# A change to a kernel

A Trainium2 kernel in raw Bass. Each change is traced through the code before it is run; then its result is given, and at the end why.

## The inputs

From the reference program:

~~~python
D_MODEL = 2048
BATCH = 1
SEQ = 256
DEPTH = 2
GRID_W = 64
D_MIX = D_MODEL
N_MIXERS = 4
D_GROUP = D_MIX // N_MIXERS
HEAD_DIM = 64
N_NA_HEADS = D_GROUP // HEAD_DIM
N_RET_HEADS = D_GROUP // HEAD_DIM
N_FFT_GROUPS = 4
FFT_GROUP_DIM = D_GROUP // N_FFT_GROUPS
NA_KH_MAX = 8
NA_KW = 16
RET_CHUNK = 128
CONV_WIDTH = 31
ROPE_BASE = 10000.0
EPS = 1e-6
N_IN_PIECES = 13
D_IN = N_IN_PIECES * D_GROUP
CTX_LEN = 256
N_MIXERS_2 = 2
N_POOL_LAYERS = (DEPTH + N_MIXERS_2 - 1) // N_MIXERS_2
N_MLA_LAYERS = DEPTH // N_MIXERS_2
POOL_WIDTH = D_MODEL
POOL_GROUPS = 4
POOL_GROUP_DIM = POOL_WIDTH // POOL_GROUPS
POOL_WINDOWS = (2, 4, 8, 16)
MLA_HEADS = 16
Q_LORA_RANK = 512
KV_LORA_RANK = 512
QK_NOPE_DIM = 128
QK_ROPE_DIM = 64
V_HEAD_DIM = 128
MLA_WIDTH = MLA_HEADS * V_HEAD_DIM
MLA_IN_WIDTH = Q_LORA_RANK + KV_LORA_RANK + QK_ROPE_DIM + MLA_WIDTH
MLA_SCALE = (QK_NOPE_DIM + QK_ROPE_DIM) ** -0.5
Q_BLOCK = 128
NORM_EPS = 1e-6
_drawn_inputs = setup_inputs
def setup_inputs(seed=0):
    out = dict(first_inputs(seed))
    for name, value in second_inputs(seed + 1).items():
        if name != "x":
            out[name + "_2"] = value
    return out
def setup_inputs(seed=0):
    import zlib
    import numpy as np
    out = dict(_drawn_inputs(seed))
    spreads = {}
    factors = {'norm_g': 8.0,
     'b_ada': 5.537,
     'na_rel_bias': 8.0,
     'conv_b': 8.0,
     'conv_ln_g': 8.0,
     'conv_ln_b': 8.0,
     'final_g': 29.602,
     'ada_b_2': 11.691,
     'pool_b_grp_2': 42.521,
     'mla_q_norm_2': 10.513,
     'post_norm_2': 3.232,
     'pool_scale_2': 4.172,
     'mla_kv_norm_2': 3.258}
    for name, (base, spread) in spreads.items():
        noise = np.random.default_rng([zlib.crc32(name.encode()), seed]).standard_normal(out[name].shape)
        drawn = base * np.exp(spread * noise) if base else spread * noise
        out[name] = __import__('jax').numpy.asarray(drawn.astype(out[name].dtype))
    for name, factor in factors.items():
        out[name] = (out[name] * factor).astype(out[name].dtype)
    return out
~~~

## The kernel

This version passes the check below. Parts that the changes do not touch are left out, as marked.

~~~python
import concourse.bass as bass
from concourse import mybir
from contextlib import ExitStack
import numpy as np
F = mybir.dt.float32
R = mybir.dt.float32r
ACT = mybir.ActivationFunctionType
ALU = mybir.AluOpType
AX = mybir.AxisListType
D = 2048
NKT = 16
EPS = 1e-6
MASKED = -1.0e30
MLA_SCALE = (128 + 64) ** -0.5
WINDOWS = (2, 4, 8, 16)
PIECES = ["f_x", "f_g", "na_q", "na_k", "na_v", "na_g", "r_q", "r_k", "r_v", "r_g",
# ... lines 17 to 22 stand in the diff
def _const_columns():
    at = 0
    for name, n in [("ident", 128), ("ones", 128), ("cc", 256), ("dist_f", 384), ("dist_b", 384),
# ... lines 26 to 30 left out
NCONST = _const_columns()
def constants():
    k = np.zeros((128, NCONST), np.float64)
    def put(name, a):
        lo, hi = CONST_COLS[name]
        k[:, lo:hi] = np.asarray(a).reshape(128, hi - lo)
# ... lines 37 to 100 left out
    gate = t[:, :, :, 2].reshape(8, 2, 128, 2, 2, 512).transpose(3, 0, 2, 1, 4, 5)
# ... lines 102 to 108 left out
PARAM_COLS = {}
def _param_columns():
    at = 0
    for name, n in [("norm_g", 32), ("conv", 272), ("logit", 32), ("final_g", 16), ("pre", 32), ("post", 32),
                    ("b_grp", 16), ("p_scale", 16), ("q_norm", 4), ("kv_norm", 4), ("c", 48)]:
        PARAM_COLS[name] = (at, at + n)
        at += n
    return at
NPARAM = _param_columns()
# ... lines 118 to 132 left out
    parts = {"norm_g": cols(i["norm_g"]), "conv": conv, "logit": np.broadcast_to(logit, (128, 32)),
             "final_g": cols(i["final_g"]), "pre": cols(i["pre_norm_2"]), "post": cols(i["post_norm_2"]),
             "b_grp": cols(i["pool_b_grp_2"]), "p_scale": cols(i["pool_scale_2"]),
             "q_norm": cols(i["mla_q_norm_2"]), "kv_norm": cols(i["mla_kv_norm_2"]), "c": c}
# ... lines 137 to 158 left out
class Token:
    def __init__(self, sem, value=None, due=0.0):
        self.sem, self.value, self.hit, self.due = sem, value, False, due
def flat(after):
    for t in after:
        if t is None:
            continue
        if isinstance(t, (list, tuple)):
            yield from flat(t)
        else:
            yield t
class Queue:
    def __init__(self, sem):
        self.sem, self.ops, self.last, self.t = sem, [], None, 0.0
    def do(self, fn, after=(), cost=0.1):
        after = list(flat(after))
        for t in after:
            t.hit = True
            self.t = max(self.t, t.due + 0.06)
        self.t += cost
        tok = Token(self.sem, None, self.t)
        self.ops.append((fn, after, tok))
        self.last = tok
        return tok
    def number(self):
        n = 0
        for _, _, tok in self.ops:
# ... lines 186 to 188 left out
    def play(self, e):
        seen = {}
        for fn, after, tok in self.ops:
            need = {}
            for t in after:
                need[t.sem.name] = max(need.get(t.sem.name, (0, t.sem)), (t.value, t.sem), key=lambda p: p[0])
            for name, (v, sem) in need.items():
                if seen.get(name, 0) < v:
                    e.wait_ge(sem, v)
                    seen[name] = v
            ins = fn(e)
            if tok.hit and tok.sem is self.sem:
                ins.then_inc(self.sem, 1)
class Slots:
    def __init__(self, places):
        self.free = [(p, []) for p in places]
    def take(self):
        return self.free.pop(0)
    def put(self, place, toks):
        self.free.append((place, list(flat([toks]))))
# ... lines 209 to 212 left out
def weave(main, ada, over):
    res, k = [], 0
    for n, u in enumerate(main):
        res.append(u)
        want = len(ada) if n + 1 >= over else len(ada) * (n + 1) // over
        res += ada[k:want]
        k = max(k, want)
    return res
def program(nc, io, out, upto=None):
    ctx = ExitStack()
    with ctx:
        def sb(name, shape, dt, c=ctx):
            return c.enter_context(nc.sbuf_tensor("s_" + name, shape, dt))
        def sem(name):
            return ctx.enter_context(nc.semaphore("m_" + name))
        NR, NH = 4, 3
        KC = sb("const", [128, NCONST], F)
        PR = sb("params", [128, NPARAM], F)
# ... lines 231 to 233 left out
        E = [sb(f"E{i}", [128, 544], F) for i in range(4)]
        OG = [sb(f"og{i}", [128, 2, 256], F) for i in range(2)]
        GB1 = sb("gb1", [128, 512], F)
        CS = sb("cs", [128, 16, 3], F)
# ... lines 238 to 241 left out
        ST = sb("stat", [128, 16], F)
# ... lines 243 to 256 left out
        W, size = overlay(
# ... lines 258 to 261 left out
            [("cqT_h", [128, 4, 256], R), ("cqT_l", [128, 4, 256], R), ("ckT_h", [128, 4, 512], R),
             ("ckT_l", [128, 4, 512], R), ("cq", [128, 2, 512], F), ("ckv", [128, 4, 512], F),
             ("kr_h", [128, 512], R), ("kr_l", [128, 512], R), ("rope", [128, 640], F)],
            [("Y2", [128, 2, 2048], F), ("", [128, 2048], F)] +
            [(f"{n}{i}", [128, k], R) for i in range(2)
             for n, k in (("qn_h", 256), ("qn_l", 256), ("kn_h", 512), ("kn_l", 512))])
        sb("room_w", [128, size // 4], F)
# ... lines 269 to 275 stand in the diff
             ("qr_l", [128, 4, 256], R), ("Pm", [128, 2, 512], F), ("PT", [128, 4, 256], F)])
        Hh = sb("Hh", [128, 2, 16, 256], R)
        Hl = sb("Hl", [128, 2, 16, 256], R)
        ps = ctx.enter_context(nc.psum_tensor("ps", [128, 8, 512], F))
        pe, act, dve, pool, sp = (Queue(sem(n)) for n in ("pe", "act", "dve", "pool", "sp"))
        ring_sems = [sem(f"ring{i}") for i in range(NR)]
        loaded, bus, table = {}, [0.0], [None]
        def K(name, lo=0, hi=None):
            a, b = CONST_COLS[name]
            return KC[:, a + lo:(b if hi is None else a + hi)]
        def P(name, lo=0, hi=None):
            a, b = PARAM_COLS[name]
            return PR[:, a + lo:(b if hi is None else a + hi)]
        def size(ap):
# ... lines 290 to 296 stand in the diff
            passes = 1 if l.dtype == R else 4
            return pe.do(lambda e: e.matmul(o, l, r, start=first, stop=last, skip_group_check=True), after,
                         max(0.02, passes * size(r) * 0.00042 * (0.27 if size(l) < 4 else 1)))
        def mm3(o, l, r, first, last, *after):
            mm(o, l[0], r[0], first, False, *after)
            mm(o, l[0], r[1], False, False)
            return mm(o, l[1], r[0], False, last)
# ... lines 304 to 308 left out
        def tt(q, o, a, b, op, *after):
            return q.do(lambda e: e.tensor_tensor(o, a, b, op), after, vcost(q, o))
        def ts(q, o, a, s1, s2, op0, op1, *after):
            if op1 is None:
                return q.do(lambda e: e.tensor_scalar(o, a, s1, None, op0), after, vcost(q, o, 0.0007))
            return q.do(lambda e: e.tensor_scalar(o, a, s1, s2, op0, op1), after, vcost(q, o, 0.0007))
        def stt(q, o, a, s1, b, op0, op1, *after):
            return q.do(lambda e: e.scalar_tensor_tensor(out=o, in0=a, scalar=s1, in1=b, op0=op0, op1=op1), after,
                        vcost(q, o))
        def cp(q, o, a, *after):
            if q is act:
                return q.do(lambda e: e.activation(o, a, ACT.Copy), after, 0.1 + 0.00084 * size(o))
            return q.do(lambda e: e.tensor_copy(o, a), after, vcost(q, o))
        def fn(f, o, a, *after, **kw):
            cost = 0.1 + 0.00084 * size(o)
            if f not in (ACT.Copy, ACT.Square, ACT.Identity, table[0]):
                cost += 1.3
                table[0] = f
            return act.do(lambda e: e.activation(o, a, f, **kw), after, cost)
# ... lines 328 to 331 left out
        def split(h, l, v, *after):
            t = cp(act, h, v, *after)
            return tt(dve, l, v, h, ALU.subtract, t)
        main = Slots([0, 1, 2, 3])
        side = Slots([4, 5, 6])
        scratch = Slots([0, 1, 2, 3])
        og = Slots([0, 1])
        def pair(name, l=None):
            v = io[name] if l is None else io[name][l]
            order = [(c, i) for i in range(4) for c in range(2)] + [(c, i) for c in (2, 3) for i in range(4)]
# ... lines 342 to 350 stand in the diff
                for g in range(4):
# ... lines 352 to 358 stand in the diff
                u += [("w", io["mla_v"][g, 0])]
                if g % 2 == 0:
                    u += [("w", io["mla_rope"][g // 2])]
                u += [("w", io["mla_qk"][2 * g + i]) for i in range(2)]
# ... lines 363 to 373 stand in the diff
        units += a_units(3, (4,))[:3]
        units += weave(w_units(3), a_units(3, (4,))[3:] + a_units(3, (5,)), 16)
        st = dict(consumed_upto=0, dma=0, pos=0, half=0, split=0, loaded=[], raw_free=[[] for _ in range(NR)])
        halves = [(n, h) for n, u in enumerate(units) if u[0] == "w" for h in range(2)]
        hl = Slots(range(NH))
        ready = {}
        def more_loads():
            while st["dma"] < len(units) and st["dma"] - NR < st["consumed_upto"]:
                n = st["dma"]
                st["loaded"].append(load(sp, raw[n % NR][:, :], units[n][1], ring_sems[n % NR], st["raw_free"][n % NR]))
                st["dma"] += 1
        done_units = set()
        def unit_read(n, tok):
            st["raw_free"][n % NR] = [tok]
            done_units.add(n)
# ... lines 389 to 398 stand in the diff
                t = split(hi_s[i][:, :], lo_s[i][:, :], v, st["loaded"][n], free)
                ready[st["split"]] = (i, t)
                st["split"] += 1
# ... lines 402 to 408 stand in the diff
                s["wait"] = w - 1
                return w <= 0
            if dve.t > pe.t + SLACK or act.t > pe.t + SLACK:
# ... lines 412 to 417 left out
        def need_time(s):
            return max([pe.t] + [t.due for t in flat([s["wait"]])]) if s["wait"] != "dve" else dve.t
        def step(s):
            try:
                s["wait"] = next(s["gen"])
                s["wait"] = 0 if s["wait"] is None else s["wait"]
# ... lines 424 to 429 stand in the diff
                for s in [s for s in sides if not s["last"]]:
                    if is_due(s):
                        step(s)
                        went = went or s["wait"] != 0
                for s in [s for s in sides if s["last"]][:1]:
                    if is_due(s):
                        step(s)
        def lend(n):
            a, b = (side, main) if n > 0 else (main, side)
            for bank in (4, 5)[:abs(n)]:
                at = [f for f in a.free if f[0] == bank]
                assert at
                a.free.remove(at[0])
                b.free.append(at[0])
        def launch(name, gen, front=False, start=False, last=False):
            s = dict(name=name, gen=gen, wait=0, last=last)
            if front:
                sides.insert(0, s)
            else:
                sides.append(s)
            if start:
                step(s)
# ... lines 452 to 462 left out
        def pump_until(there):
            for _ in range(2000):
# ... lines 465 to 467 left out
                for s in list(sides):
# ... lines 469 to 471 left out
                    else:
                        waiting.append(s)
# ... lines 474 to 478 left out
        def prepared(h, k, can=lambda k: True):
            for j in range(k, min(k + AHEAD, NKT - 1) + 1, 2):
                if j == k or can(j):
                    pump_until(lambda: j in h)
# ... lines 483 to 490 stand in the diff
            i, t = ready.pop(k)
            return (hi_s[i], lo_s[i]), t, i
        def give_back(i, tok):
            hl.put(i, tok)
            more_splits()
        ada = dict(bank=[], rows=[], br=[])
        mod_ready, mod_read = {}, {0: [], 1: []}
        br_sem = sem("br")
        def load_bias(l, j, *after):
            load(sp, BR[0:2, :], io["b_ada"][l, j, 0:2], br_sem, *after)
            return load(sp, BR[32:34, :], io["b_ada"][l, j, 2:4], br_sem, *after)
        def ada_unit(n):
            _, _, l, j, u = units[n]
# ... lines 504 to 541 left out
        def chunk_a(stat, tiles, nk, need, evacs, hooks={}):
            banks = [[main.take() for _ in tiles] for _ in evacs]
            for u in range(nk // 4):
                for c, evac in enumerate(evacs):
                    for h in (2 * u, 2 * u + 1):
                        w, w_tok, slot = next_half()
                        last = []
                        for kt in (2 * h, 2 * h + 1):
                            for n, t in enumerate(tiles):
                                b, free = banks[c][n]
                                o = 512 * (kt % 2)
                                last.append(mm3(ps[:, b, :], stat(kt, t), [p[:, o:o + 512] for p in w], kt == 0,
                                                kt == nk - 1, w_tok, need(kt), free if kt == 0 else None))
                        give_back(slot, last[-1])
                        if (c, h) in hooks:
                            hooks[c, h](last[-1])
                        if h == nk // 2 - 1:
# ... lines 559 to 564 stand in the diff
                w, w_tok, slot = next_half()
                for j in range(8):
                    kt = 8 * part + j
                    last = mm3(shape(b), [p[:, 128 * j:128 * (j + 1)] for p in w], rhs(kt), kt == 0, kt == 15,
                               w_tok, need(kt), free if kt == 0 else None)
# ... lines 570 to 574 left out
        def b_half(jobs):
            w, w_tok, slot = next_half()
# ... lines 577 to 587 left out
        def sums(src, i, junk, *after):
            return fn(ACT.Square, junk, src, *after, accum_out=SS[:, i[0], i[1]:i[1] + 1])
        def inv_rms(tiles, parts, n, col, *after):
            k = len(tiles)
            t0, o = tiles[0], ST[:, col:col + k]
            if parts > 1:
                t = dve.do(lambda e: e.tensor_reduce(o, SS[:, t0:t0 + k, 0:parts], AX.X, ALU.add), after)
            else:
                t = cp(dve, o, SS[:, t0:t0 + k, 0], after)
            t = fn(ACT.Sqrt, o, o, t, bias=K("eps"), scale=1.0 / n)
            return recip(o, o, t)
# ... lines 599 to 619 left out
        def row_broadcast(dst, col_ap, reads, after, res, name):
# ... lines 621 to 626 left out
            t = mm(ps[:, b, :], K("ones"), E[n][:, 0:512], True, True, t, free)
            scratch.put(n, t)
            t = cp(act, dst, ps[:, b, :], t, reads)
            side.put(b, t)
# ... lines 631 to 648 stand in the diff
        t = tt(dve, a_, a_, x, ALU.max, t)
        te = fn(ACT.Exp, e_, a_, t, scale=-1.0)
        t = ts(dve, s_, e_, 2.0, None, ALU.add, None, te)
        t = recip(s_, s_, t)
        t = tt(dve, s_, s_, e_, ALU.mult, t)
# ... lines 654 to 664 left out
        YB, CT = W["YB"], W["CT"]
        W1, G, qT, kT, dec, nb, dft = (W[n] for n in ("W1", "G", "qT", "kT", "dec", "nb", "dft"))
        uT, PQ, acc, FX = HU["uT"], HU["PQ"], HU["acc"], HU["FX"]
        TQ, TK = three(W1[:, 0, 0:1024], 2), three(W1[:, 0, 1024:2048], 2)
        V0, V1 = three(W1[:, 1, 0:1024], 2), three(W1[:, 1, 1024:2048], 2)
        G0, G1 = G[:, 0], G[:, 1]
        dec_slots, nb_slots = Slots([0, 1]), Slots([0, 1])
        dft_sem, nb_sems = sem("dft"), [sem("nb0"), sem("nb1")]
        places = {n: [] for n in ("TQ", "TK", "V0", "V1", "G0", "G1", "qk", "uT", "PQ", "acc", "FX", "dft",
                                  "H0", "H1", "rn0", "rn1", "rn2", "X")}
        def own(*names):
            toks = [places[n] for n in names]
            assert None not in toks, names
            for n in names:
                places[n] = None
            return toks
        def give(name, *toks):
            places[name] = list(flat(toks))
# ... lines 683 to 685 left out
        def keep(dst, name, f=ACT.Copy):
            done, free = [], []
            def ev(i, o, t):
                if i == 0:
                    free[:] = own_when(name)
                done.append(fn(f, dst[:, i, :], o, t, free))
                return done[-1]
            return ev, done
        def rotate(dst, name):
            done, free = [], []
# ... lines 696 to 711 left out
        def pair_transposed(q_tok, k_tok):
            while places["qk"] is None:
                yield 1
            free, n, got = own("qk"), 0, []
# ... lines 716 to 753 left out
        def layer1(l, x_ready):
# ... lines 755 to 768 left out
            def stat(s):
                return lambda k, i: [p[:, s, k, 128 * i:128 * (i + 1)] for p in (Hh, Hl)]
            def piece(ev, hooks={}):
                chunk_a(stat(hT), [0, 1], NKT, need_h, [ev], hooks)
# ... lines 773 to 776 left out
            ev_a, a_tok = keep(TQ, "TQ")
            u_tok = []
            def ev_b(i, o, t):
                t = fn(ACT.Sigmoid, TK[:, i, :], o, t)
                u_tok.append(tt(dve, TQ[:, i, :], TQ[:, i, :], TK[:, i, :], ALU.mult, t, a_tok[i]))
                if i == 1:
                    launch("conv", conv(), last=True)
                return t
            def conv():
# ... lines 786 to 822 left out
                for b2 in range(2):
# ... lines 824 to 828 left out
                    for j in range(2):
                        ct = 2 * b2 + j
                        t = fn(ACT.Silu, acc[:, ct, :], ps[:, b, 256 * j:256 * (j + 1)], tp,
                               bias=cw(ct, 33), scale=cw(ct, 32))
                    side.put(b, t)
                    yield y_tok
                give("uT", tp)
# ... lines 836 to 845 stand in the diff
                piece(ev_v)
            ev, nq = keep(TQ, "TQ")
# ... lines 848 to 855 stand in the diff
                biases, mx_read = {}, {0: [], 1: []}
                def bias(h):
                    d, free = nb_slots.take()
                    t = load(sp, nb[:, d, :], io["na_bias"][l, h], nb_sems[d], free)
# ... lines 860 to 862 left out
                for pr in range(4):
# ... lines 864 to 916 left out
                    t = split(Hh[:, oT, pr, :], Hl[:, oT, pr, :], OG[n][:, 0, :], t, hfree)
                    og.put(n, t)
                    o_tok[pr] = t
                    yield t
                give("qk", pe.last)
# ... lines 922 to 929 stand in the diff
            piece(ev)
            ev, rg = keep(G1, "G1", ACT.Silu)
            piece(ev)
            def retention():
                qk = yield from pair_transposed(rq, rk)
# ... lines 935 to 982 left out
                for pr in range(4):
# ... lines 984 to 989 left out
                    fx = t
                    t = split(Hh[:, oT, 4 + pr, :], Hl[:, oT, 4 + pr, :], OG[n][:, 0, :], t, ofree)
                    og.put(n, t)
                    o_tok[4 + pr] = t
                give("G1", g)
# ... lines 995 to 1003 stand in the diff
                free, pq = own("PQ"), []
                for g in range(4):
                    b, bfree = side.take()
                    for i in range(2):
                        tp = mm(ps[:, b, :], FX[:, i, 128 * g:128 * (g + 1)], dft[:, i, :], i == 0, i == 1,
# ... lines 1009 to 1041 left out
                def ev(i, o, t):
                    o_done.append(tt(dve, dst[:, i, :], o, gate[:, i, :], ALU.mult, t, gate_tok, free))
                    return o_done[-1]
# ... lines 1045 to 1109 left out
        h2 = {0: {}, 1: {}}
        ctx_sem, spill_sem, reload_sem, ct_sem = sem("ctx"), sem("spill"), sem("reload"), sem("ct")
        def context_prep():
# ... lines 1113 to 1116 left out
            for i in range(2):
                t = load(sp, W1[:, i, :], io["ctx_in"][128 * i:128 * (i + 1), :], ctx_sem, free)
            yield t
            sq = []
# ... lines 1121 to 1127 left out
            xn = [ts(dve, W1[:, i, :], W1[:, i, :], ST[:, 2 + i:3 + i], None, ALU.mult, None, t) for i in range(2)]
# ... lines 1129 to 1137 left out
        def latent_prep(s, src, src_tok, l, k_after):
            M = MOD[l % 2]
            c = 1 - s
            return feature_major(
                src, lambda k: (Hh[:, s, k:k + 2, :], Hl[:, s, k:k + 2, :]),
                lambda k: M[:, 1, k, c:c + 1], lambda k: M[:, 0, k, c:c + 1],
                lambda k: [src_tok, k_after, mod_ready[l, k // 4]], h2[s].__setitem__)
        def layer2(x_tok):
# ... lines 1146 to 1153 left out
            t = tt(dve, S2, S2, ST[:, 0:2], ALU.mult, t)
            xn = [ts(dve, YB[:, 2048 * i:2048 * (i + 1)], YB[:, 4096 + 2048 * i:6144 + 2048 * i], ST[:, 4 + i:5 + i],
                     None, ALU.mult, None, t, places["TQ"]) for i in range(2)]
# ... lines 1157 to 1163 stand in the diff
                return [h2[0][k], h2[1][k]]
            PH, PL = XR["PH"], XR["PL"]
            for _ in range(4):
                scratch.take()
# ... lines 1168 to 1173 left out
            def pooled(g, i):
                w, slot = WINDOWS[g], i % 2
# ... lines 1176 to 1205 left out
                def ev(o, t):
                    t = fn(ACT.Silu, Yk[:, k], o, t, xn_read)
                    y_tok[k] = ts(pool, Yk[:, k], Yk[:, k], P("p_scale", k, k + 1), None, ALU.mult, None, t)
                    return t
                return ev
            def grp_ev(k):
                def ev(o, t):
                    yt_tok[k] = stt(dve, Yk[:, k], o, P("b_grp", k, k + 1), Yk[:, k], ALU.add, ALU.mult, t, y_tok[k])
                    return yt_tok[k]
                return ev
            def bank(b):
# ... lines 1217 to 1228 stand in the diff
                for half in range(2):
                    jobs = []
                    for i in (2 * half, 2 * half + 1):
                        jobs.append((lambda k: [three(PH[:, k, :], 2), three(PL[:, k, :], 2)], bank,
                                     lambda k: pt[k], grp_ev(4 * g + i)))
                    b_half(jobs)
                    if g == 3 and half == 0:
                        early = y_parts(range(12), yt_tok, h_read, Yk)
# ... lines 1237 to 1239 left out
            parts = {**early, **rest}
# ... lines 1241 to 1243 left out
            Y = YB[:, :].rearrange("p (t n) -> p t n", t=4)
            M = MOD[0]
            tiles = [(1, 0), (1, 1), (0, 0), (0, 1)]
            pump_until(lambda: (2, 5) in mod_ready)
            for i in range(2):
                reload = load(sp, X[:, i, :], out[128 * i:128 * (i + 1), :], reload_sem, grp_read, spill)
            ct0 = load(sp, CT[:, :], io["ctx_in"][0:128, :], ct_sem, pe.last)
# ... lines 1251 to 1263 stand in the diff
                    t = sums(o, (j, c), E[e][:, 0:512], t, efree)
                    scratch.put(e, t)
                    sq[j, c] = t
                    t = tt(dve, Y[:, j, 512 * c:512 * (c + 1)], o, GB2[s][:, :], ALU.mult, t, gb[s])
# ... lines 1268 to 1298 stand in the diff
                for i in range(2):
                    r = inv_rms([i], 4, D, 8 + i, [sq[i, c] for c in range(4)])
                    q = []
                    for c in range(4):
# ... lines 1303 to 1305 left out
                        e, efree = scratch.take()
                        q.append(sums(CT[:, v], (i, c), E[e][:, 0:512], t, efree))
                        scratch.put(e, q[-1])
                        yield "dve"
                    r = inv_rms([i], 4, D, 12 + i, q)
# ... lines 1311 to 1337 stand in the diff
            def low_rank(dst, sq, done, row):
                def ev(n, o, t):
                    done.append(fn(ACT.Copy, dst[:, n, :], o, t))
                    e, efree = scratch.take()
                    t = sums(o, (n, row), E[e][:, 0:512], t, efree)
                    scratch.put(e, t)
                    sq.append(t)
                    return t
                return ev
            cq_tok, cq_sq, ck_tok, ck_sq = [], [], [], []
            lat = [(1, 0), (1, 1)]
            keys = [(0, 0), (0, 1), (1, 0), (1, 1)]
            chunk_a(stat, lat, NKT, need_lat, [low_rank(cq, cq_sq, cq_tok, 4)])
            def normed(name, src, tok, sq, tiles, col, mul, dst, width, row):
# ... lines 1352 to 1359 left out
                for b2 in range(4 // per):
# ... lines 1361 to 1379 left out
                    for j in range(per):
                        done[name, k + j] = t
                    yield nt
            done = {}
            GX = X
# ... lines 1385 to 1391 stand in the diff
            gate_chunk(0)
            gate_chunk(1)
            pump_until(lambda: 15 in h2[0])
            launch("cq", normed("cq", cq, cq_tok, cq_sq, 2, 0, lambda k: P("q_norm", k, k + 1), cqT, 256, 4))
# ... lines 1396 to 1525 left out
                            def ev(o, t, i=i):
                                gen = turned(o, t, [p[:, i, :] for p in qr], qr_read)
                                gens.append((i, gen))
                                return next(gen)
# ... lines 1530 to 1539 left out
                        def ev(o, t):
                            t = split(dst[0][:, :], dst[1][:, :], o, t, scores_read[h % 2])
                            qk_tok.setdefault(h, []).append(t)
                            return t
# ... lines 1544 to 1553 left out
            Y = W["Y2"]
            M = MOD[1]
            GBs = [GB1, W["GB0"]]
            gb_read, sq, yg = {0: [dve.last], 1: [dve.last, pe.last]}, {}, {}
            def out_chunk(c):
                gb, b = {}, c % 2
# ... lines 1560 to 1562 left out
                def ev(n, o, t):
                    pump_until(lambda: "g" in gb)
                    e, efree = scratch.take()
                    t = sums(o, (n, c), E[e][:, 0:512], t, efree)
                    scratch.put(e, t)
                    sq[n, c] = t
                    t = tt(dve, Y[:, n, 512 * c:512 * (c + 1)], o, GBs[b][:, :], ALU.mult, t, gb["g"])
                    gb_read[b] = [t]
                    yg[n, c] = t
                    return t
                return ev, hook
            def o_stat(k, t):
                return [p[:, 0, k, 128 * t[1]:128 * (t[1] + 1)] for p in (Hh, Hl)]
# ... lines 1576 to 1582 stand in the diff
            for i in range(2):
                r = inv_rms([i], 4, D, 8 + i, [sq[i, c] for c in range(4)])
                t = stt(dve, X[:, i, :], Y[:, i, :], ST[:, 8 + i:9 + i], X[:, i, :], ALU.mult, ALU.add, r, yg[i, 3], reload)
                o_done = load(sp, out[128 * i:128 * (i + 1), :], X[:, i, :], spill_sem, t)
            sp.do(lambda e: None, [o_done])
        x_sums = []
        for i in range(2):
            for c in range(4):
                n, free = scratch.take()
                x_sums.append(sums(X[:, i, 512 * c:512 * (c + 1)], (i, c), E[n][:, 0:512], x_tok, free))
                scratch.put(n, x_sums[-1])
        x_tok = x_sums
        if upto is None or upto > 0:
            x_tok = layer1(0, x_tok)
# ... lines 1597 to 1607 stand in the diff
        @block.sync
        def _(e):
            sp.play(e)
        @block.scalar
        def _(e):
            act.play(e)
        @block.tensor
        def _(e):
            pe.play(e)
        @block.vector
        def _(e):
            dve.play(e)
        @block.gpsimd
        def _(e):
            pool.play(e)
def kernel(**inputs):
# ... lines 1624 to 1627 left out
    io = {n: nc.dram_tensor("in_" + n, a.shape, mybir.dt.from_np(a.dtype), kind="ExternalInput").ap()
# ... lines 1629 to 1633 left out
~~~

## The check

Each version is built for the chip and then run in the instruction-level simulator with its race detector on. The run must end, and the outputs must be finite and agree with the reference within bounds. A version can fail by a data race, a semaphore race, a deadlock, NaN or inf, wrong values, a read of memory that it has not written, or a refusal by the build. The simulator fills memory that was never written with NaN and refuses most reads of bytes that still belong to an earlier tile.

## Change 1, to the kernel above

~~~diff
--- before.py
+++ after.py
@@ -17,6 +17,7 @@
           "cv_a", "cv_b", "cv_g"]
 ORDER = ["cv_a", "cv_b", "na_v", "na_q", "na_k", "na_g", "r_v", "r_q", "r_k", "r_g",
          "f_x", "cv_g", "f_g"]
+EARLY_PIECES = ["cv_a", "cv_b", "na_v", "r_v", "f_x", "na_g"]
 OUT_ORDER = ["na", "ret", "cv", "fft"]
 CONCAT = ["fft", "na", "ret", "cv"]
 CONST_COLS = {}
@@ -269,7 +270,8 @@
         XR, size = overlay([("X", [128, 2, 2048], F)], [("PH", [128, 4, 512], R), ("PL", [128, 4, 512], R)])
         sb("room_x", [128, size // 4], F)
         HU, _ = overlay(
-            [("", [128, 6144], F), ("uT", [128, 4, 286], F)],
+            [("", [128, 4096], F), ("S0", [128, 2, 2, 512], F), ("uT", [128, 4, 286], F), ("", [128, 5000], F),
+             ("S1", [128, 2, 2, 512], F)],
             [("", [128, 6144], F), ("PQ", [128, 4, 512], F), ("", [128, 6144], F), ("acc", [128, 4, 256], F),
              ("FX", [128, 2, 512], F)],
             [("", [128, 4096], F), ("V", [128, 2, 4, 512], F), ("", [128, 4096], F), ("qr_h", [128, 4, 256], R),
@@ -290,7 +292,9 @@
             return int(np.prod(ap.shape[1:]))
         def load(q, dst, src, s, *after):
             loaded[s.name] = loaded.get(s.name, 0) + 16
+            last = q.last
             t = q.do(lambda e: e.dma_start(dst, src).then_inc(s, 16), after, 0.05)
+            q.last = last
             bus[0] = max(bus[0], t.due) + 128 * 4 * size(dst) / 360e3
             return Token(s, loaded[s.name], bus[0] + 2.0)
         def mm(o, l, r, first, last, *after):
@@ -342,9 +346,9 @@
             return [("w", v[c, i]) for c, i in order]
         def w_units(l):
             if l < 2:
-                u = [("w", io["w_in"][l, PIECES.index(p), i]) for p in ORDER for i in range(4)]
-                if l == 0:
-                    u[:12] = [("w", io["w_in"][l, PIECES.index(p), i]) for i in range(4) for p in ORDER[:3]]
+                early = EARLY_PIECES if l == 0 else []
+                u = [("w", io["w_in"][l, PIECES.index(p), i]) for i in range(4) for p in early]
+                u += [("w", io["w_in"][l, PIECES.index(p), i]) for p in ORDER if p not in early for i in range(4)]
                 return u + [("w", io["w_pw"][l, 0, 0]), ("w", io["w_fft"][l, 0, 0])] + pair("w_out", l)
             if l == 2:
                 u = []
@@ -352,7 +356,7 @@
                     u += [("w", io["pool_in"][4 * g + i]) for i in range(4)]
                     u += [("w", io["pool_in"][16 + 4 * g + i]) for i in range(4)]
                     u += [("w", io["pool_grp"][g])]
-                return u + [("w", io["pool_out"][c, i]) for c in range(4) for i in range(4)]
+                return u + [("w", io["pool_out"][c, i]) for c in (0, 1, 2, 3, 3) for i in range(4)]
             chunk = [[("w", io["mla_in"][c, i]) for i in range(4)] for c in range(6)]
             u = chunk[0] + chunk[2] + chunk[3] + chunk[1] + [("w", io["mla_kr"][0])] + chunk[4] + chunk[5]
             for g in range(4):
@@ -363,11 +367,15 @@
             return u + pair("mla_out")
         def a_units(l, jobs):
             return [("ada", io["w_ada"][l, j, u], l, j, u) for j in jobs for u in range(8)]
+        NEP, FIRST = len(EARLY_PIECES), ((3, 4, 5, 6, 7, 8, 8), (3, 4, 5, 6, 7, 8, 8), (3, 4, 5, 6, 7, 8, 8))
         first, m0 = [a_units(0, [j]) for j in range(4)], w_units(0)
         units = first[0]
         for j in range(1, 4):
-            units += first[j][:4] + m0[3 * j - 3:3 * j - 1] + first[j][4:6] + m0[3 * j - 1:3 * j] + first[j][6:]
-        units += weave(m0[9:], a_units(0, (4, 5)) + a_units(1, range(4)), 54) + a_units(1, (4,))[:3]
+            at = FIRST[j - 1]
+            units += first[j][:at[0]]
+            for i in range(NEP):
+                units += [m0[NEP * (j - 1) + i]] + first[j][at[i]:at[i + 1]]
+        units += weave(m0[3 * NEP:], a_units(0, (4, 5)) + a_units(1, range(4)), 63 - 3 * NEP) + a_units(1, (4,))[:3]
         units += weave(w_units(1), a_units(1, (4,))[3:] + a_units(1, (5,)) + a_units(2, range(4)), 54)
         units += a_units(2, (4,))[:3]
         units += weave(w_units(2), a_units(2, (4,))[3:] + a_units(2, (5,)) + a_units(3, range(4)), 44)
@@ -389,10 +397,13 @@
             while st["consumed_upto"] in done_units:
                 st["consumed_upto"] += 1
             more_loads()
-        def more_splits():
+        def more_splits(needed=None):
             while st["split"] < len(halves) and hl.free:
                 n, h = halves[st["split"]]
                 if n >= st["dma"]:
+                    return
+                if st["split"] != needed and max(t.due for t in flat([st["loaded"][n], hl.free[0][1]])) > \
+                        max(pe.t, dve.t) + EARLY:
                     return
                 i, free = hl.take()
                 v = raw[n % NR][:, 1024 * h:1024 * (h + 1)]
@@ -402,7 +413,7 @@
                 if h == 1:
                     unit_read(n, t)
         sides = []
-        SLACK, CALM, AHEAD = 6.0, 3.0, 4
+        SLACK, CALM, AHEAD, EARLY = 4.0, 1.0, 4, -0.5
         def is_due(s):
             w = s["wait"]
             if isinstance(w, int):
@@ -424,6 +435,7 @@
             except StopIteration:
                 sides.remove(s)
         def pump(budget=2.2):
+            more_splits()
             begin, went = pe.t, True
             while went and pe.t < begin + budget:
                 went = False
@@ -483,8 +495,8 @@
             return h[k]
         def next_half():
             work_off_ada()
-            more_splits()
             k = st["half"]
+            more_splits(k)
             st["half"] += 1
             if k % 2 == 1:
                 st["pos"] += 1
@@ -559,6 +571,29 @@
                             for n, t in enumerate(tiles):
                                 main.put(banks[c][n][0], evac(n, ps[:, banks[c][n][0], :], last[n - len(tiles)]))
                         pump()
+        def early_chunks(stat, need, evacs):
+            banks = {}
+            for q in range(4):
+                for c, (held, evac) in enumerate(evacs):
+                    if q == 0 or not held:
+                        banks[c] = [main.take() for _ in range(2)]
+                    for h in (2 * q, 2 * q + 1):
+                        w, w_tok, slot = next_half()
+                        last = []
+                        for kt in (2 * h, 2 * h + 1):
+                            for i in range(2):
+                                b, free = banks[c][i]
+                                o = 512 * (kt % 2)
+                                first = kt == (0 if held else 4 * q)
+                                last.append(mm3(ps[:, b, :], stat(kt, i), [p[:, o:o + 512] for p in w], first,
+                                                kt == (15 if held else 4 * q + 3), w_tok, need(kt),
+                                                free if first else None))
+                        give_back(slot, last[-1])
+                        if h % 2 and (q == 3 or not held):
+                            for i in range(2):
+                                b = banks[c][i][0]
+                                main.put(b, evac(q, i, ps[:, b, :], last[2 + i]))
+                        pump()
         def b_tile(rhs, shape, need, evac):
             b, free = main.take()
             for part in range(2):
@@ -631,18 +666,20 @@
             res[name] = t
         X = XR["X"]
         start_sem = sem("start")
-        load(act, PR[:, :], io["params"], start_sem)
-        params = load(act, KC[:, :], io["const"], start_sem)
+        c_lo, c_hi = PARAM_COLS["c"]
+        c_tok = load(sp, PR[:, c_lo:c_hi], io["params"][:, c_lo:c_hi], sem("c"))
+        more_loads()
+        cs_ready = fn(ACT.Silu, CS[:, :, :], P("c").rearrange("p (k c) -> p k c", k=16), c_tok)
         x_sem = sem("x")
         for t2 in range(2):
             x_tok = load(act, X[:, t2, :], io["x_in"][128 * t2:128 * (t2 + 1), :], x_sem)
-        more_loads()
+        load(act, PR[:, 0:c_lo], io["params"][:, 0:c_lo], start_sem)
+        params = load(act, KC[:, :], io["const"], start_sem)
         t0 = fill(dve, ps[:, 7, :], 0.0)
         fill(dve, BR[:, :], 0.0)
         for i in range(4):
             t = fill(dve, E[i][:, :], 0.0)
         ada["bank"] = [t0, t]
-        cs_ready = fn(ACT.Silu, CS[:, :, :], P("c").rearrange("p (k c) -> p k c", k=16), params)
         x = P("logit")
         a_, e_, s_, s2, p_, m_ = (LG[:, i, :] for i in range(6))
         t = ts(dve, a_, x, -1.0, None, ALU.mult, None, params)
@@ -836,10 +873,31 @@
                 give("PQ", tp)
                 made["s"] = t
             ev_v, nv = keep(V0, "V0")
+            rv, fx, ng = [], [], []
             if l == 0:
+                def summed(store, dst, done, name=None, gate=False):
+                    part = {}
+                    def ev(q, i, o, t):
+                        if q == 0:
+                            t = cp(act, store[:, i, :], o, t)
+                        elif q < 3:
+                            t = tt(dve, store[:, i, :], o, store[:, i, :], ALU.add, t, part[i])
+                        else:
+                            if i == 0:
+                                part["own"] = own(name) if name else []
+                            t = tt(dve, dst[:, i, :], o, store[:, i, :], ALU.add, t, part[i], part["own"])
+                            done.append(fn(ACT.Silu, dst[:, i, :], dst[:, i, :], t) if gate else t)
+                        part[i] = t
+                        return t
+                    return False, ev
+                S0, S1 = HU["S0"], HU["S1"]
                 lend(2)
-                chunk_a(stat(hT), [0, 1], NKT, need_h, [ev_a, ev_b, ev_v])
+                early_chunks(stat(hT), need_h, [
+                    summed(S0[:, 0], TQ, a_tok, "TQ"), (True, lambda q, i, o, t: ev_b(i, o, t)),
+                    summed(S0[:, 1], V0, nv, "V0"), summed(S1[:, 0], V1, rv, "V1"),
+                    summed(FX, FX, fx, "FX"), summed(S1[:, 1], G0, ng, "G0", True)])
                 lend(-2)
+                give("H1", dve.last)
             else:
                 piece(ev_a)
                 piece(ev_b)
@@ -848,8 +906,9 @@
             piece(ev)
             ev, nk = keep(TK, "TK")
             piece(ev)
-            ev, ng = keep(G0, "G0", ACT.Silu)
-            piece(ev)
+            if l == 1:
+                ev, ng = keep(G0, "G0", ACT.Silu)
+                piece(ev)
             def neighbours():
                 qk = yield from pair_transposed(nq, nk)
                 hfree = places["H1"]
@@ -922,8 +981,9 @@
                 give("V0", o_done)
                 give("G0", g)
             launch("na", neighbours())
-            ev, rv = keep(V1, "V1")
-            piece(ev)
+            if l == 1:
+                ev, rv = keep(V1, "V1")
+                piece(ev)
             ev, rq = rotate(TQ, "TQ")
             piece(ev)
             ev, rk = rotate(TK, "TK")
@@ -995,9 +1055,10 @@
                 give("TK", fx)
                 give("rn0", g)
             launch("ret", retention())
-            ev, fx = keep(FX, "FX")
             dft_tok = load(sp, dft[:, :, :], three(io["dft"], 2), dft_sem, places["dft"])
-            piece(ev)
+            if l == 1:
+                ev, fx = keep(FX, "FX")
+                piece(ev)
             def fourier():
                 while places["PQ"] is None:
                     yield 1
@@ -1157,7 +1218,7 @@
             xs = [fn(ACT.Copy, X[:, i, :], YB[:, 4096 + 2048 * i:6144 + 2048 * i], r, scale=ST[:, i:i + 1])
                   for i in range(2)]
             for i in range(2):
-                spill = load(sp, out[128 * i:128 * (i + 1), :], X[:, i, :], spill_sem, xs[i])
+                spill = load(act, out[128 * i:128 * (i + 1), :], X[:, i, :], spill_sem, xs[i])
             launch("prep", latent_prep(1, lambda i: YB[:, 2048 * i:2048 * (i + 1)], xn, 2, places["H1"]), front=True)
             def need_h(k):
                 prepared(h2[1], k)
@@ -1217,12 +1278,32 @@
                 return three(ps[:, b, :], 2)
             def rhs(k):
                 return [p[:, :, k, :] for p in (Hh, Hl)]
-            xn_read = None
+            def first_tiles():
+                got, banks = {}, [main.take(), main.take()]
+                def work(c, part, s):
+                    if (c, part) not in got:
+                        got[c, part] = next_half()
+                    w, w_tok, slot = got[c, part]
+                    b, free = banks[c]
+                    for j in range(8):
+                        kt = 8 * part + j
+                        h = prepared(h2[1], kt) if s else h2[0][kt]
+                        t = mm3(ps[:, b, 256 * s:256 * (s + 1)], [p[:, 128 * j:128 * (j + 1)] for p in w],
+                                [p[:, s, kt, :] for p in (Hh, Hl)], kt == 0, kt == 15, w_tok, h,
+                                free if kt == 0 else None)
+                    if s:
+                        give_back(slot, t)
+                    pump()
+                    return t
+                for c, part, s in ((0, 0, 0), (0, 1, 0), (1, 0, 0), (0, 0, 1), (1, 1, 0), (0, 1, 1), (1, 0, 1), (1, 1, 1)):
+                    t = work(c, part, s)
+                    if (part, s) == (1, 1):
+                        main.put(banks[c][0], pooled(0, c)(bank(banks[c][0]), t))
+            first_tiles()
+            xn_read = [pe.last]
             for g in range(4):
-                for i in range(4):
+                for i in range(2 if g == 0 else 0, 4):
                     b_tile(rhs, bank, need_h, pooled(g, i))
-                    if xn_read is None:
-                        xn_read = [pe.last]
                 for i in range(4):
                     b_tile(rhs, bank, need_h, gate_ev(4 * g + i))
                 h_read = pe.last
@@ -1251,13 +1332,15 @@
             GB2 = [W["GB0"], GB1]
             gb_read = {0: [pe.last], 1: [dve.last]}
             sq, yg = {}, {}
+            def out_stat(k, t):
+                return [p[:, t[0], k, 128 * t[1]:128 * (t[1] + 1)] for p in (Hh, Hl)]
             for c in range(4):
                 gb = {}
                 def make_gate(_, s, c=c, gb=gb):
                     launch("gate", row_broadcast(GB2[s][:, :], M[:, 2, 4 * c:4 * c + 4, 1 - s], list(gb_read[s]),
                                                  mod_ready[2, 4 + c // 2], gb, s))
-                def ev(n, o, t, c=c, gb=gb):
-                    s, i = tiles[n]
+                def ev(n, o, t, c=c, gb=gb, among=tiles):
+                    s, i = among[n]
                     pump_until(lambda: s in gb)
                     j = 2 * s + i
                     e, efree = scratch.take()
@@ -1268,31 +1351,36 @@
                     gb_read[s] = [t]
                     yg[j, c] = t
                     return t
-                chunk_a(lambda k, t: [p[:, t[0], k, 128 * t[1]:128 * (t[1] + 1)] for p in (Hh, Hl)], tiles, NKT,
-                        lambda k: parts[k], [ev],
-                        {(0, 3): lambda _: make_gate(_, 1), (0, 4): lambda _: make_gate(_, 0)})
+                hooks = {(0, 3): lambda _: make_gate(_, 1), (0, 4): lambda _: make_gate(_, 0)}
+                if c < 3:
+                    chunk_a(out_stat, tiles, NKT, lambda k: parts[k], [ev], hooks)
+                else:
+                    chunk_a(out_stat, tiles[:2], NKT, lambda k: parts[k], [ev], hooks)
+                    y_read, xs = pe.last, {}
+            lend(-2)
+            def latent_end():
+                xn = []
+                for i in range(2):
+                    r, q = inv_rms([2 + i], 4, D, 10 + i, [sq[2 + i, c] for c in range(4)]), []
+                    for c in range(4):
+                        v = slice(512 * c, 512 * (c + 1))
+                        t = stt(dve, X[:, i, v], Y[:, 2 + i, v], ST[:, 10 + i:11 + i], X[:, i, v], ALU.mult, ALU.add,
+                                r, yg[2 + i, 3], reload)
+                        e, efree = scratch.take()
+                        q.append(sums(X[:, i, v], (2 + i, c), E[e][:, 0:512], t, efree))
+                        scratch.put(e, q[-1])
+                        if c == 1:
+                            yield 0
+                    xs[i] = load(act, out[128 * i:128 * (i + 1), :], X[:, i, :], spill_sem, t, reload)
+                    r = inv_rms([2 + i], 4, D, 14 + i, q)
+                    xn.append(ts(dve, Y[:, 2 + i, :], X[:, i, :], ST[:, 14 + i:15 + i], None, ALU.mult, None, r))
+                yield from latent_prep(1, lambda i: Y[:, 2 + i, :], xn, 3, y_read)
+            h2[1].clear()
+            launch("prep", latent_end(), front=True)
+            chunk_a(out_stat, tiles[2:], NKT, lambda k: parts[k], [lambda n, o, t: ev(n, o, t, among=tiles[2:])])
             mod_read[0] = [dve.last, pool.last]
-            lend(-2)
-            y_read = pe.last
-            ry = [inv_rms([2 + i], 4, D, 10 + i, [sq[2 + i, c] for c in range(4)]) for i in range(2)]
-            xs, xn = [], []
-            for i in range(2):
-                q = []
-                for c in range(4):
-                    v = slice(512 * c, 512 * (c + 1))
-                    t = stt(dve, X[:, i, v], Y[:, 2 + i, v], ST[:, 10 + i:11 + i], X[:, i, v], ALU.mult, ALU.add,
-                            ry[i], yg[2 + i, 3], reload)
-                    e, efree = scratch.take()
-                    q.append(sums(X[:, i, v], (2 + i, c), E[e][:, 0:512], t, efree))
-                    scratch.put(e, q[-1])
-                xs.append(t)
-                rx = inv_rms([2 + i], 4, D, 14 + i, q)
-                xn.append(ts(dve, Y[:, 2 + i, :], X[:, i, :], ST[:, 14 + i:15 + i], None, ALU.mult, None, rx))
-            for i in range(2):
-                sp3 = load(sp, out[128 * i:128 * (i + 1), :], X[:, i, :], spill_sem, xs[i], reload)
-            for s in (0, 1):
-                h2[s].clear()
-            lat = latent_prep(1, lambda i: Y[:, 2 + i, :], xn, 3, y_read)
+            h2[0].clear()
+            ctx_read = pe.last
             def context():
                 yield "dve"
                 ct_tok, xn = ct0, []
@@ -1311,27 +1399,26 @@
                     t = ts(dve, Y[:, i, :], CT[:, :], ST[:, 12 + i:13 + i], None, ALU.mult, None, r)
                     xn.append(t)
                     if i == 0:
-                        ct_tok = load(sp, CT[:, :], io["ctx_in"][128:256, :], ct_sem, t, q)
+                        ct_tok = load(act, CT[:, :], io["ctx_in"][128:256, :], ct_sem, t, q)
                     yield ct_tok if i == 0 else xn
-                yield from latent_prep(0, lambda i: Y[:, i, :], xn, 3, y_read)
-            return lat, context, sp3
+                yield from latent_prep(0, lambda i: Y[:, i, :], xn, 3, ctx_read)
+            return context, xs
         def y_parts(ks, yt_tok, h_read, Yk):
             return {k: split(Hh[:, :, k, :], Hl[:, :, k, :], Yk[:, k], yt_tok[k], h_read) for k in ks}
-        def layer3(lat_prep, context, spill):
+        def layer3(context, xs):
             cqT, ckT = [W["cqT_h"], W["cqT_l"]], [W["ckT_h"], W["ckT_l"]]
             kr = [W["kr_h"], W["kr_l"]]
             cq, ckv, RT = W["cq"], W["ckv"], W["rope"]
             V, Pm, PT = HU["V"], HU["Pm"], HU["PT"]
             qr = [HU["qr_h"], HU["qr_l"]]
             rope_sem = sem("rope")
-            rope_tok = load(sp, RT[:, :], io["rope"], rope_sem, pe.last)
+            rope_tok = load(sp, RT[:, :], io["rope"], rope_sem, pe.last, dve.last)
             def need_lat(k):
                 prepared(h2[1], k)
                 return h2[1][k]
             def need_ctx(k):
                 prepared(h2[0], k)
                 return h2[0][k]
-            launch("prep", lat_prep, front=True)
             launch("ctx", context())
             def stat(k, t):
                 return [p[:, t[0], k, 128 * t[1]:128 * (t[1] + 1)] for p in (Hh, Hl)]
@@ -1385,7 +1472,7 @@
             g_tok = {}
             def gate_chunk(c):
                 def ev(n, o, t):
-                    t = fn(ACT.Silu, GX[:, n, 512 * c:512 * (c + 1)], o, t, spill)
+                    t = fn(ACT.Silu, GX[:, n, 512 * c:512 * (c + 1)], o, t, xs[0], xs[1])
                     g_tok[c, n] = t
                     return t
                 chunk_a(stat, lat, NKT, need_lat, [ev])
@@ -1576,7 +1663,7 @@
             (ev0, hook0), (ev1, hook1) = out_chunk(0), out_chunk(1)
             chunk_a(o_stat, lat, NKT, need_o, [ev0, ev1], {(0, 2): hook0, (1, 2): hook1})
             for i in range(2):
-                reload = load(sp, X[:, i, :], out[128 * i:128 * (i + 1), :], reload_sem, dve.last, spill)
+                reload = load(sp, X[:, i, :], out[128 * i:128 * (i + 1), :], reload_sem, dve.last, xs[0], xs[1])
             for c in (2, 3):
                 ev, hook = out_chunk(c)
                 chunk_a(o_stat, lat, NKT, need_o, [ev], {(0, 2): hook})
@@ -1597,11 +1684,11 @@
         if upto is None or upto > 1:
             x_tok = layer1(1, x_tok)
         if upto is None or upto > 2:
-            prep, context, sp3 = layer2(x_tok)
+            context, xs = layer2(x_tok)
         if upto is None:
-            layer3(prep, context, sp3)
+            layer3(context, xs)
         if upto is not None:
-            sp.do(lambda e: None, st["loaded"][-NR:] + ([sp3] if upto > 2 else []))
+            sp.do(lambda e: None, st["loaded"][-NR:] + ([xs[1]] if upto > 2 else []))
         for q in (pe, act, dve, pool, sp):
             q.number()
         block = ctx.enter_context(nc.Block())
~~~

### Trace

**Step 1: the hunks.**
- `EARLY_PIECES`: six projections of layer 0 that run quarter by quarter.
- `HU`: new `S0` at floats 4096–6144 and `S1` at 12288–14336; `uT` keeps 6144–7288.
- `load`: restores `q.last`.
- `w_units`, `FIRST`, weave: the order of streamed units; `pool_out` chunk 3 twice.
- `more_splits(needed)`, `EARLY`, `pump`: when weight halves are split; `SLACK`, `CALM`: when side jobs are due.
- `early_chunks`, `summed`: partial sums through SBUF; banks from `main`.
- Start-up: a separate load of `c` on a new semaphore, `params` later.
- `layer1`: `ng`, `rv`, `fx` move for layer 0; `give("H1", dve.last)`.
- Layer 2: spill on ACT; `first_tiles`; last output chunk split; `latent_end` a side generator.
- Layer 3: `xs` replaces `spill`; rope waits on `dve.last`.

**Step 2: unit order against consumption.** For j = 1 the list is `first[1][:3]`, then m0[0], [3:4], m0[1], [4:5], m0[2], [5:6], m0[3], [6:7], m0[4], [7:8], m0[5], [8:8]. All eight ada units and six w units appear once. j = 3 places m0[12..17], and the weave continues at m0[18:], quarter 3. `early_chunks` loops q outside and c inside, with evacs in the order cv_a, cv_b, na_v, r_v, f_x, na_g, equal to `EARLY_PIECES`. The remaining order na_q, na_k, r_q, r_k, r_g, cv_g, f_g fits the pieces guarded by `l == 1`. Modulation for quarter 1 needs j = 1, finished before m0[5]. In layer 2, `(0, 1, 2, 3, 3)` gives 56 units; `over` 44 still ends the ada units before chunk 3 starts at unit 48.

**Step 3: do the banks in `early_chunks` last?** `lend(2)` makes six. At q = 0, c0 takes 0,1; c1 (held) takes 2,3; c2 takes 4,5; c3 reuses 0,1 after their evacuation tokens. Held c1 starts at kt 0 and stops at kt 15; the others start at kt 4q. The PSUM page of the Trainium skill says a start clears the written bits of its whole bank. No two open groups share a bank here, so nothing is lost. `last` has four tokens for the second half, and `last[2 + i]` is kt odd, tile i. All banks return before `lend(-2)`. Conv now pumps longer while the side holds only bank 6; its printed part takes and returns one bank at a time, the rest is left out.

**Step 4: `summed`.** q = 0: ACT copies the bank into the store. q = 1, 2: DVE adds in place, waiting on `part[i]`. q = 3: DVE writes the destination, waiting also on `own(name)`. `own` asserts that the place is not None; all places start as `[]`, neither FX nor G0 was owned before, and TQ, V0 and V1 are given back with `xn` before `early_chunks`. Each tensor_tensor has one PSUM input, which is legal. `ev_b` reads `a_tok[i]`, appended by c0 just before c1 evacuates. na_g gets Silu on ACT after the sum, in place, and the token goes to `ng`.

**Step 5: do S0 and S1 overlap live data?** The sizes suggest that `HU` lies over `Hh` (0–8192) and `Hl` (8192–16384). S0 is then half 1 of `Hh`, k 0–7, and S1 the same in `Hl`. `uT`, `acc` (14336–15360) and `FX` (15360–16384) do not meet them. The attention split writes `Hh[:, oT, pr, :]` with `hfree = places["H1"]`, now `dve.last`. DVE's increments are numbered in order, so that token covers every last read. Retention's `ofree` is left out, but its split follows DVE work emitted later. `hT` is left out; the passing layout already keeps FX and uT beside it, so it should be half 0.

**Step 6: does removing the wait on `params` from `cs_ready` expose constants?** ACT formerly waited on `params` there, and later used `K("eps")`. Now ACT next runs `te = fn(ACT.Exp, e_, a_, t)`, whose `t` follows a DVE instruction waiting on `params`. That Exp precedes `x_sums` in the queue, so later ACT reads are ordered, and so are the E junk writes after the DVE fills. Later DVE work is behind the same wait. Any PE reads of constants in or behind `ada_unit` are left out; any fed by a later ACT or DVE result is ordered. `c` is the last 48 columns (456–504), so the two loads of `PR` do not overlap.

**Step 7: can `more_splits` starve?** The early return applies only to halves other than `needed`. Splits are sequential, so at `next_half` either k is already in `ready` or it is next and forced. Three slots suffice for the normal loops.

**Step 8: `first_tiles` with three slots.** Halves are taken in the order (0,0), (0,1), (1,0): three held. (0,0,1) returns the first, then (1,1,0) takes the fourth. Maximum three. Do two starts collide in a bank? Bank of c = 0: s = 0 ends at (0,1,0), then s = 1 starts at (0,0,1). Bank of c = 1: s = 0 ends at (1,1,0), before (1,0,1). A start clears bits, not data, so the finished half survives. `xn_read` is unbound during these calls; the printed use is in `gate_ev`, called later. Part of `pooled` is left out.

**Step 9: the end of layer 2.** The first chunk-3 call covers s = 1; `y_read` follows it, so `latent_end` may overwrite `Hh[:, 1]` while the second call reads s = 0. `among` gives j = 2,3 then 0,1, and `gb` for both s comes from the first call's hooks. SS rows 2 + i are rewritten only after `inv_rms` read them, through r, stt, sums. Y rows 2,3 are overwritten after every stt, through q. The layer-3 modulation is ready by Step 2. `h2[0]` is cleared after its last use, and `ctx_read` covers s = 0.

**Step 10: semaphores and moved DMAs.** `spill_sem` goes 16, 32, then 48 (xs[0]) and 64 (xs[1]). Could a wait for 48 be met by mixed increments? Both consumers name xs[0] and xs[1], and `play` keeps the maximum, 64. `xs` is filled before `gate_chunk`, since `need_lat` needs transposes of both `xn`. Rope formerly sat behind the SP store waiting on DVE; that store is now on ACT, and `dve.last` on the rope load replaces the lost order. With `q.last` restored, no DMA gets two increments.

**Step 11: weighing.** Nothing printed fails. The riskiest access is the partial sums in S0/S1 under the later attention split, closed by `give("H1", dve.last)`; next is the rope load, closed by `dve.last`. The residue is in left-out lines of conv, `pooled` and `ada_unit`. The forecast is a pass.

Verdict before the run: it passes the check (chance of passing: 82 in 100).

### Result

The version passed the check.

## Why change 1 passed

A near version failed with a data race:

~~~text
RaceCondition: Single-core race (core 0)
READ(s_GB0) without proper synchronization with prior op WRITE(s_rope) that updates m_rope to 16, but this READ only waited on m_rope >= 0. The prior op is SDMA packets on HWDGE queue of SP (qSPDynamicHW) engines 0,1,2,3,4,5,6,7,8,9,10,11,12,13,14,15 (#444 on engine 0).
Prior Instruction I-878 :  SP DMACopy wait:S[m_pe]>=869 out=[dt.float32@s_rope_set:[[640, 128], [1, 640]]] in=[dt.float32@in_rope_set:[[640, 128], [1, 640]]] queue=qSPDynamicHW mode=Copy oob_is_err=True cce_op=AluOpType.bypass single_packet=False ant_dge_precooked=True  update:S[m_rope]+=16
[cut]
~~~

From that version to this one:

~~~diff
--- before.py
+++ after.py
@@ -1281,5 +1281,5 @@
             def first_tiles():
                 got, banks = {}, [main.take(), main.take()]
-                def work(c, part, s, keep_it=True):
+                def work(c, part, s):
                     if (c, part) not in got:
                         got[c, part] = next_half()
@@ -1296,9 +1296,8 @@
                     pump()
                     return t
-                for c, part, s in ((0, 0, 0), (0, 1, 0), (1, 0, 0), (0, 0, 1), (1, 0, 1), (1, 1, 0)):
-                    work(c, part, s)
-                for c in range(2):
-                    t = work(c, 1, 1)
-                    main.put(banks[c][0], pooled(0, c)(bank(banks[c][0]), t))
+                for c, part, s in ((0, 0, 0), (0, 1, 0), (1, 0, 0), (0, 0, 1), (1, 1, 0), (0, 1, 1), (1, 0, 1), (1, 1, 1)):
+                    t = work(c, part, s)
+                    if (part, s) == (1, 1):
+                        main.put(banks[c][0], pooled(0, c)(bank(banks[c][0]), t))
             first_tiles()
             xn_read = [pe.last]
@@ -1414,5 +1413,5 @@
             qr = [HU["qr_h"], HU["qr_l"]]
             rope_sem = sem("rope")
-            rope_tok = load(sp, RT[:, :], io["rope"], rope_sem, pe.last)
+            rope_tok = load(sp, RT[:, :], io["rope"], rope_sem, pe.last, dve.last)
             def need_lat(k):
                 prepared(h2[1], k)
~~~

The break that the message reports was at the rope-table load that opens `layer3`. The last output chunk of layer 2 evacuates its context tiles with a DVE multiply by `GB2[s][:, :]`. For s = 0 that is `W["GB0"]`, whose bytes the `rope` buffer reuses, as the message shows; the layout line for `GB0` is not printed. That multiply is emitted after the last matmul of its chunk, and the message shows that the wait on `pe.last` did not cover it. The message is cut before it names the reading instruction; this multiply is the printed reader that fits.

In the kernel before the change, SP carried the order. The latent store `sp3 = load(sp, ...)` waited on `xs[i]`, DVE results emitted after every such multiply, and the rope load came behind that wait. The change issues that store from `act`, so this wait leaves SP.

The near version issued `load(sp, RT[:, :], io["rope"], rope_sem, pe.last)`, and its message prints exactly one wait, `S[m_pe]>=869`, with a READ of `s_GB0` unordered against the WRITE of `s_rope`. Here `pe.last, dve.last` is passed. DVE tokens are numbered in queue order, so that one wait covers the multiplies. The deciding rule, that a DMA write must be ordered after an engine's earlier reads of the bytes, here by a semaphore wait, is drawn from the message and the code.

The other hunk between the two versions, in `first_tiles`, does not bear on this race. It mends a second fault that the message does not report: the near version ran `(1, 0, 1)` before `(1, 1, 0)`, so the start for s = 1 cleared the written bits of a bank whose s = 0 sum was still open, and the rest of that sum would overwrite its first half.

The trace in hindsight. The forecast was right. Step 10 decided it: it saw that the moved store took SP's DVE wait with it and closed the gap with `dve.last`, though it did not name `GB0` as the buffer at risk. Step 8 rightly checked the other line of difference, the order of the starts within each bank of `first_tiles`. Step 11 ranked the S0/S1 sums above this load; the near run puts the shown hazard at the load. 

Steps 3, 5, 6 and 8 leaned on left-out parts of `conv`, `hT`, `ofree`, `ada_unit` and `pooled`. Step 5 also inferred that `HU` lies over `Hh` and `Hl`. The pass settles those doubts for the simulator; a run on a chip is not run.

To carry over. When a DMA that waited on an engine moves to another queue, check each later DMA on the old queue that relied on that wait, and ask whether its remaining tokens cover the last reads of the bytes it overwrites, evacuations after the last matmul included.
